# A change to a kernel

A Trainium2 kernel in Tile. Each change is traced through the code before it is run; then its result is given, and at the end why.

## The inputs

From the reference program:

~~~python
D_MODEL = 1024
BATCH = 1
SEQ = 1024
DEPTH = 1
D_RNN = D_MODEL
RNN_BLOCKS = 8
RNN_BLOCK_W = D_RNN // RNN_BLOCKS
CONV_RNN = 4
RG_LRU_C = 8.0
DIFF_HEADS = 4
DIFF_HEAD_DIM = 64
DIFF_QK = DIFF_HEADS * 2 * DIFF_HEAD_DIM
DIFF_WIDTH = DIFF_HEADS * 2 * DIFF_HEAD_DIM
FOX_HEADS = 8
FOX_HEAD_DIM = 64
FOX_WIDTH = FOX_HEADS * FOX_HEAD_DIM
N_BUCKETS = 32
MAX_EXACT = N_BUCKETS // 2
MAX_DISTANCE = 128
Q_BLOCK = 128
D_FF = ((8 * D_MODEL // 3 + 127) // 128) * 128
CONV_FFN = 3
N_BRANCH = 3
EPS = 1e-6
IN_WIDTHS = (D_RNN, D_RNN, DIFF_QK, DIFF_QK, DIFF_WIDTH, FOX_WIDTH, FOX_WIDTH, FOX_WIDTH, FOX_HEADS, N_BRANCH * D_MODEL)
N_IN = int(sum(IN_WIDTHS))
IN_SPLITS = tuple(int(v) for v in np.cumsum(IN_WIDTHS)[:-1])
MIX_WIDTH = 2 * D_MODEL
SSD_WIDTH = MIX_WIDTH // 2
SSD_HEAD_DIM = 64
SSD_HEADS = SSD_WIDTH // SSD_HEAD_DIM
SSD_GROUPS = 2
SSD_HEADS_PER_GROUP = SSD_HEADS // SSD_GROUPS
SSD_STATE = 128
SSD_CONV = 4
SSD_CHUNK = 128
HGRN_WIDTH = MIX_WIDTH // 4
def setup_inputs(seed=0):
    out = dict(first_inputs(seed))
    for name, value in second_inputs(seed + 1).items():
        if name != "x":
            out[name + "_2"] = value
    return out
def setup_inputs(seed=0):
    import zlib
    import numpy as np
    out = dict(_drawn_inputs(seed))
    spreads = {}
    factors = {'rg_b_r': 64.0,
     'rg_b_i': 55.795,
     'diff_lq1': 8.0,
     'diff_subln_g': 4.408,
     'gate_b': 8.0,
     'norm2_g': 4.648,
     'ffn_conv_b': 4.464,
     'ssd_d_2': 2.671}
    for name, (base, spread) in spreads.items():
        noise = np.random.default_rng([zlib.crc32(name.encode()), seed]).standard_normal(out[name].shape)
        drawn = base * np.exp(spread * noise) if base else spread * noise
        out[name] = __import__('jax').numpy.asarray(drawn.astype(out[name].dtype))
    for name, factor in factors.items():
        out[name] = (out[name] * factor).astype(out[name].dtype)
    return out
~~~

## The kernel

This version passes the check below. Parts that the changes do not touch are left out, as marked.

~~~python
import math
from contextlib import ExitStack, contextmanager
from itertools import chain, islice
import numpy as np
import concourse.bass as bass
import concourse.tile as tile
from concourse import mybir
F32 = mybir.dt.float32
F32R = mybir.dt.float32r
I32 = mybir.dt.int32
AF = mybir.ActivationFunctionType
ALU = mybir.AluOpType
AX = mybir.AxisListType
PSUM = bass.MemoryType.PSUM
DRAM = bass.MemoryType.DRAM
P = 128
T = 1024
NT = 8
D = 1024
# ... lines 20 to 31 left out
        return math.trunc(v / q) * q
    a = cut(math.pi / 2, 11)
    b = cut(math.pi / 2 - a, 11)
    return a, b, math.pi / 2 - a - b
def constants():
    i = np.arange(P)
    oh = np.zeros((32, T), np.float32)
    for n in range(T):
        oh[bucket(T - 1 - n), n] = 1.0
    mk = np.zeros((7, P, P), np.int32)
    for lv in range(7):
        b = 64 >> lv
        mk[lv] = (i[:, None] // (2 * b) == i[None, :] // (2 * b)) & (i[:, None] % (2 * b) < b) & (i[None, :] % (2 * b) >= b)
    eye = np.eye(P, dtype=np.float32)
    return {
        "ident": eye,
        "onehot": oh,
        "flip": np.ascontiguousarray(eye[::-1]),
        "cmask": np.where(i[:, None] >= i[None, :], 0.0, 1e30).astype(np.float32),
        "hmask": mk,
        "triu": np.where(i[:, None] <= i[None, :], 0.0, -3e38).astype(np.float32),
    }
class K:
    def __init__(s, tc, I, C, ctx):
        s.tc, s.nc, s.I, s.C, s.ctx = tc, tc.nc, I, C, ctx
        pool = lambda name, bufs, **k: ctx.enter_context(tc.tile_pool(name=name, bufs=bufs, **k))
        s.cst = pool("cst", 1)
        s.small = pool("small", 4)
# ... lines 60 to 84 stand in the diff
        for c in main:
            owed += c * ratio
            while owed > 0:
                got = next(fill, None)
                if got is None:
                    break
                owed -= got
        for _ in fill:
            pass
    def consts(s):
        nc = s.nc
        s.ident = s.cst.tile([P, P], F32, name="ident")
        s.mh = s.cst.tile([P, 1], F32, name="mh")
        nc.gpsimd.memset(s.mh, -0.5)
        s.one = s.cst.tile([P, 1], F32, name="one")
        nc.gpsimd.memset(s.one, 1.0)
    VEC = [
        ("rnn_conv_w", 32), ("rnn_conv_b", 8), ("rg_b_r", 8), ("rg_b_i", 8), ("rg_a", 8),
        ("gate_b", 24), ("diff_subln_g", 1),
        ("ffn_conv_w", 132), ("ffn_conv_b", 44),
        ("ssd_conv_w_2", 48), ("ssd_conv_b_2", 12), ("ssd_norm_w_2", 8), ("hgrn_norm_w_2", 4),
        ("s5_norm_w_2", 4), ("hgrn_lower_bounds_2", 4), ("s5_glu_b_2", 8), ("s5_d_2", 4),
    ]
    def vectors(s, vp):
        nc = s.nc
        rows = sum(r for _, r in s.VEC)
        nb = (rows + P - 1) // P
        s.cv = s.cst.tile([P, nb * P], F32, name="cv")
        s.col = {}
        raw = vp.tile([P, nb, P], F32, name="vraw")
        nc.gpsimd.memset(raw, 0.0)
        at = 0
# ... lines 117 to 128 left out
        for b in range(nb):
            t = s.tt()
# ... lines 131 to 136 left out
        raw = s.wp.tile(shape, F32, name=s.nm("wr"), tag="wr", bufs=s.NW[0])
        s.nc.sync.dma_start(out=raw, in_=src)
        return raw
    def wload(s, src, shape, raw=None):
        raw = raw or s.wraw(src, shape)
        hi = s.wp.tile(shape, F32R, name=s.nm("wh"), tag="wh", bufs=s.NW[1])
        lo = s.wp.tile(shape, F32R, name=s.nm("wl"), tag="wl", bufs=s.NW[2])
        return s.split(raw, hi, lo, s.weng)
    NW = (3, 4, 4)
    def wc(s, src, c0, n=P, raw=None):
        return s.wload(src[:, :, c0 : c0 + n], [P, src.shape[1], n], raw)
# ... lines 148 to 162 left out
        ps = ps[:, half * 512 : half * 512 + 512]
# ... lines 164 to 168 left out
    def proj_c(s, ps, w, H, m=P):
# ... lines 170 to 181 left out
    def proj_cy(s, ps, w, H, m=P):
# ... lines 183 to 186 left out
            for f, h, l in ((slice(0, 512), H[0], H[2]), (slice(512, 1024), H[1], H[3])):
                s.mm(ps[:m, f], a, h[:, k, :], k == 0, False)
                s.mm(ps[:m, f], a, l[:, k, :], False, False)
                s.mm(ps[:m, f], b, h[:, k, :], False, k == nk - 1)
            if k % 2:
                yield 2.6
    def proj_t(s, ps, w, H, t):
        h, l = (H[0], H[2]) if t < 4 else (H[1], H[3])
        c = (t % 4) * P
        for i, (k, whi, wlo) in enumerate(w):
            st, sp = i == 0, i == len(w) - 1
            a, b = h[:, k, c : c + P], l[:, k, c : c + P]
            s.mm(ps, a, whi, st, False)
            s.mm(ps, a, wlo, False, False)
            s.mm(ps, b, whi, False, sp)
    def slot(s, b=False, shape=(P, 8, 512)):
        return (s.hb if b else s.hp).tile(list(shape), F32R, name=s.nm("H"), tag="H")
    def newH(s):
        return [s.slot() for _ in range(4)]
    def rstd(s, ss, n, cols=1):
        nc = s.nc
        v = s.small.tile([P, cols], F32, name=s.nm("var"), tag=f"var{cols}")
        r = s.small.tile([P, cols], F32, name=s.nm("rstd"), tag=f"rstd{cols}")
        nc.gpsimd.tensor_scalar(out=v, in0=ss, scalar1=1.0 / n, scalar2=EPS, op0=ALU.mult, op1=ALU.add)
        for c in range(cols):
            nc.gpsimd.tensor_tensor(out=r[:, c : c + 1], in0=v[:, c : c + 1], in1=s.mh, op=ALU.pow)
        return r
    def to_H(s, xn, H, t, new=None):
# ... lines 215 to 221 stand in the diff
            for k in range(n):
                nc.tensor.transpose(ps[:, k * P : (k + 1) * P], xn[:, (k0 + k) * P : (k0 + k + 1) * P], s.ident)
            ps = ps.rearrange("p (k c) -> p k c", c=P)
            o = hi[:, k0 : k0 + n, c : c + P]
            nc.scalar.activation(o, ps, AF.Copy)
            nc.vector.tensor_tensor(out=lo[:, k0 : k0 + n, c : c + P], in0=ps, in1=o.bitcast(F32), op=ALU.subtract)
    def bcast(s, pool, src, n, name, bufs=1):
        t = pool.tile([P, n], F32, name=s.nm(name), tag=name, bufs=bufs)
        s.nc.sync.dma_start(out=t, in_=src.partition_broadcast(P))
        return t
    def norm(s, xt, G, pool, tag="xn", bufs=2):
        nc = s.nc
        xn = pool.tile([P, D], F32, name=s.nm("xn"), tag=tag, bufs=bufs)
        ss = s.sm("ssq")
        nc.scalar.activation(xn, xt, AF.Square, accum_out=ss)
        r = s.rstd(ss, D)
        nc.vector.scalar_tensor_tensor(out=xn, in0=xt, scalar=r, in1=G, op0=ALU.mult, op1=ALU.mult)
        return xn
    def stage_h1(s, p, bias):
        nc = s.nc
        w_in = s.I["w_in"][0].rearrange("(k p) c -> p k c", p=P)
        H = s.newH()
        G = None
        s.pre = []
        for t in range(NT):
            xt = p.tile([P, D], F32, name=s.nm("x"), tag="x", bufs=4)
            nc.sync.dma_start(out=xt, in_=s.I["x"][0, t * P : (t + 1) * P, :])
            if t == 0:
                nc.sync.dma_start(out=s.ident, in_=s.C["ident"])
                G = s.bcast(p, s.I["norm1_g"][0], D, "g1")
            if t == 4:
                s.pre = [(s.pp(), s.wc(w_in, j * P)) for j in range(2)]
            if t in (4, 5):
                s.proj_h(*s.pre[t - 4], H, 0)
            s.to_H(s.norm(xt, G, p, "xn", 4), H, t, s.tt if t > 4 and t % 2 else s.pp)
            if t in (1, 3):
                next(bias, None)
        for ps, w in s.pre:
            s.proj_h(ps, w, H, 1)
        return H
    def gates(s, p, H, out):
        nc = s.nc
        w_in = s.I["w_in"][0].rearrange("(k p) c -> p k c", p=P)
        gb = s.cst.tile([P, 24], F32, name="gbh")
        nc.vector.tensor_scalar(out=gb, in0=s.cv[:, s.col["gate_b"] : s.col["gate_b"] + 24], scalar1=0.5, scalar2=None, op0=ALU.mult)
        for j in range(24):
            w = s.wc(w_in, 5128 + j * P)
            ps = s.pp()
            yield from s.proj_cy(ps, w, H)
            g = p.tile([P, T], F32, name=s.nm("g"), tag="g", bufs=2)
            nc.scalar.activation(g, ps, AF.Tanh, bias=gb[:, j : j + 1], scale=0.5)
            nc.sync.dma_start(out=out[j], in_=g)
            yield 0.0
    def rnn(s, p, H, out, gates):
        nc = s.nc
        w_in = s.I["w_in"][0].rearrange("(k p) c -> p k c", p=P)
        v = lambda n: p.tile([P, 8], F32, name=n, bufs=1)
        av = s.cv[:, s.col["rg_a"] : s.col["rg_a"] + 8]
        sp = s.softplus(av, -1.0, lambda: p.tile([P, 8], F32, name=s.nm("sp"), tag=s.nm("sp")))
        nsp8, sp8 = v("nsp8"), v("sp8")
        nc.vector.tensor_scalar(out=sp8, in0=sp, scalar1=8.0, scalar2=None, op0=ALU.mult)
        nc.vector.tensor_scalar(out=nsp8, in0=sp, scalar1=-8.0, scalar2=None, op0=ALU.mult)
        gw = []
        for n in ("rg_w_r", "rg_w_i"):
            raw = p.tile([P, 8, P], F32, name=n + "raw", tag="a2", bufs=1)
            nc.sync.dma_start(out=raw, in_=s.I[n][0].rearrange("n c d -> c n d"))
            gw.append(s.split(raw, p.tile([P, 8, P], F32R, name=n + "h", bufs=1), p.tile([P, 8, P], F32R, name=n + "l", bufs=1)))
        big = lambda n, b, dt=F32: p.tile([P, T], dt, name=s.nm(n), tag=n, bufs=b)
        def conv(j):
            if j < 2:
                ps = s.pre[j][0]
            else:
                ps = s.pp()
                s.proj_c(ps, s.wc(w_in, j * P), H)
# ... lines 296 to 302 left out
        def ri(j, x):
            res = []
            for (wh, wl), bias in zip(gw, ("rg_b_r", "rg_b_i")):
                ps = s.pp()
# ... lines 307 to 328 left out
        def gate(j, r, h):
            ps = s.pp()
            s.proj_c(ps, s.wc(w_in, 1024 + j * P), H)
# ... lines 332 to 335 left out
        for g in range(5):
# ... lines 337 to 342 left out
            if g == 0:
                for _ in islice(gates, 5):
                    pass
# ... lines 346 to 374 left out
    def lam_and_bias(s, p, TBd):
# ... lines 376 to 382 left out
        for hf in range(2):
            t = s.tt()
# ... lines 385 to 391 left out
        for h in range(4):
# ... lines 393 to 396 left out
            for hf in range(2):
                t = s.tt()
# ... lines 399 to 414 left out
    def qk(s, p, w, H, scale, tag, res):
        nc = s.nc
        ps = s.pp()
# ... lines 418 to 421 left out
        for c, (r, o) in enumerate((halves, halves[::-1])):
            if l is not None:
                nc.scalar.activation(h[o, c, :], ps[r], AF.Copy, scale=scale)
            nc.scalar.activation(h[r, c, :], ps[r], AF.Copy, scale=scale)
            nc.vector.scalar_tensor_tensor(out=h[o, c, :] if l is None else l[r], in0=ps[r], scalar=scale, in1=h[r, c, :].bitcast(F32), op0=ALU.mult, op1=ALU.subtract)
        res.append((h, l))
    def att_proj(s, p, H, u, R):
        w_in = s.I["w_in"][0].rearrange("(k p) c -> p k c", p=P)
        base, i = (2048, u) if u < 4 else (3584, u - 4)
        res = []
        yield from s.qk(p, s.wc(w_in, base + i * P), H, -0.125, "q", res)
        yield from s.qk(p, s.wc(w_in, base + 512 + i * P), H, 1.0, "k", res)
        q, k = res
        if u % 2 == 0:
            s.V = [p.tile([P, NT, P], F32, name=s.nm("v"), tag="v", bufs=3) for _ in range(2)]
            w = s.wt(w_in, base + 1024 + i * P)
            for t in range(0, NT, 2):
                ps = s.pp()
# ... lines 440 to 455 left out
    def transpose_row(s, pt, w, nk):
        nc = s.nc
        for b0 in range(0, nk // P, 4):
            nb = min(4, nk // P - b0)
            t = s.tt()
            for b in range(nb):
                nc.tensor.transpose(t[:, b * P : b * P + P], w[:, (b0 + b) * P : (b0 + b + 1) * P], s.ident)
            t3 = t.rearrange("p (b c) -> p b c", c=P)
            if b0 == 0:
                nc.scalar.activation(pt[:, b0 : b0 + nb, :], t3[:, :nb, :], AF.Copy)
            else:
                nc.vector.tensor_copy(pt[:, b0 : b0 + nb, :], t3[:, :nb, :])
    def sm(s, n):
        return s.small.tile([P, 1], F32, name=s.nm(n), tag=n)
    def diff_steps(s, p, R, u, tb, nlam, g8, out):
        nc = s.nc
        q, k, v = R[u]
        def first(i, res):
            nk = (i + 1) * P
            E, S = [], []
            for c in range(2):
                ps = s.ss()
# ... lines 478 to 491 left out
        def second(i, e, r0, res):
# ... lines 493 to 495 left out
            o = s.tt()
            for b in range(i + 1):
                nc.tensor.matmul(out=o[:, :P], lhsT=pt[:, b, :], rhs=v[:, b, :], start=b == 0, stop=b == i)
            ob = p.tile([P, P], F32, name=s.nm("ob"), tag="ob", bufs=2)
            ssq = s.sm("ssqo")
            nc.scalar.activation(ob, o[:, :P], AF.Square, scale=r0, accum_out=ssq)
            rs = s.rstd(ssq, P)
            nc.vector.tensor_scalar(out=ob, in0=o[:, :P], scalar1=r0, scalar2=rs, op0=ALU.mult, op1=ALU.mult)
            res += [i, ob]
            yield 0.22 * (i + 1)
        def third(i, ob):
            t = s.tt()
            nc.tensor.transpose(t[:, :P], ob, s.ident)
# ... lines 509 to 528 left out
    def fox_forget(s, p, gp, H, out):
        nc = s.nc
        w_in = s.I["w_in"][0].rearrange("(k p) c -> p k c", p=P)
        ps = s.pp()
        s.proj_c(ps, s.wc(w_in, 5120, 8), H, 8)
# ... lines 534 to 539 left out
        rows = d.rearrange("h (c t) -> (h c) t", t=P)
        nc.sync.dma_start(out=d, in_=z)
        parts = wide()[:64].rearrange("p (n t) -> p n t", t=P)
        at = iter(range(NT))
        take = lambda: parts[:, next(at), :]
        x = take()
        nc.sync.dma_start(out=x, in_=rows)
# ... lines 547 to 553 left out
    def fox_steps(s, p, R, u, mask, csum, out):
# ... lines 555 to 557 left out
        for a in range(2):
            nb = p.tile([P, T], F32, name=s.nm("nb"), tag="nb", bufs=2)
            nc.sync.dma_start(out=nb, in_=csum[(u - 4) * 2 + a].partition_broadcast(P))
            nc.vector.tensor_scalar(out=nb, in0=nb, scalar1=-1.0, scalar2=None, op0=ALU.mult)
            NB.append(nb)
        def first(i, out):
            nk = (i + 1) * P
            res = []
            for a in range(2):
                ps = s.ss()
# ... lines 568 to 580 left out
            out += [i, res]
        def second(i, res, out):
            ob = p.tile([P, P], F32, name=s.nm("ob"), tag="ob", bufs=2)
            pts = []
            for e, _ in res:
                pt = p.tile([P, NT, P], F32, name=s.nm("pt"), tag="pt", bufs=2)
                s.transpose_row(pt, e, (i + 1) * P)
                pts.append(pt)
                yield 0.11 * (i + 1)
            o = s.tt()
            for a, (pt, (_, r0)) in enumerate(zip(pts, res)):
                oa = o[:, a * 64 : a * 64 + 64]
                for b in range(i + 1):
                    nc.tensor.matmul(out=oa, lhsT=pt[:, b, :], rhs=v[:, b, a * 64 : a * 64 + 64], start=b == 0, stop=b == i)
                nc.vector.tensor_scalar(out=ob[:, a * 64 : a * 64 + 64], in0=oa, scalar1=r0, scalar2=None, op0=ALU.mult)
                yield 0.22 * (i + 1)
            out += [i, ob]
        def third(i, ob):
            t = s.tt()
            nc.tensor.transpose(t[:, :P], ob, s.ident)
            yT = p.tile([P, P], F32, name=s.nm("yT"), tag="yT", bufs=2)
            nc.scalar.activation(yT, t[:, :P], AF.Copy)
            nc.sync.dma_start(out=out[:, i * P : i * P + P], in_=yT)
        yield from s.stages(first, second, third)
    def stage_branches(s, YR, YD, YF, G, MR, TBd):
        nc = s.nc
        GATES = (4, 3, 4, 2, 4, 3, 3, 0)
        with ExitStack() as x:
# ... lines 609 to 615 stand in the diff
                    s.vectors(vp)
                    for _ in bias:
                        pass
                gates = s.gates(gp, H, G)
# ... lines 620 to 626 stand in the diff
                g8 = c1.tile([P, 1], F32, name="g8")
                nc.vector.tensor_scalar(out=g8, in0=s.vec("diff_subln_g"), scalar1=1.0 - (0.8 - 0.6 * math.exp(0.0)), scalar2=None, op0=ALU.mult)
                p = x.enter_context(s.tc.tile_pool(name="att", bufs=1))
                s.pend = [None, None]
                R = {}
                for _ in s.att_proj(p, H, 0, R):
                    pass
                for u in range(8):
                    if u < 4:
                        tb = p.tile([P, T], F32, name=s.nm("tb"), tag="nb", bufs=2)
                        nc.sync.dma_start(out=tb, in_=TBd[u])
                        main = s.diff_steps(p, R, u, tb, s.nlam, g8, YD[u])
                    else:
                        main = s.fox_steps(p, R, u, mask, csum, YF[u - 4])
                    if u == 7:
                        main = chain(main, s.behind(), s.behind())
                    def fill():
                        if u == 1:
                            yield s.fox_forget(p, gp, H, csum)
                        if u < 7:
                            yield from s.att_proj(p, H, u + 1, R)
                        yield from islice(gates, 5 * GATES[u])
                        if u == 7:
                            yield from s.merge_rnn(gp, G, YR, YD, MR)
                    n = 10.4 * (GATES[u] + (2 if u < 7 else 8) + (2 if u in (1, 3, 5) else 0) + (1 if u == 1 else 0))
                    s.weave(main, fill(), n / (24.0 if u < 4 else 36.0))
    def merge_rnn(s, p, G, YR, YD, MR):
        nc = s.nc
# ... lines 655 to 662 left out
        for d in range(NT):
            w = s.wc(src, d * P)
            g = big()
            nc.sync.dma_start(out=g, in_=G[d])
            ps = s.pp()
# ... lines 668 to 671 left out
    def load_Y(s, p, Y, bufs):
        y4 = [s.slot(False, (P, 2, 4, 512)) for _ in range(2)]
# ... lines 674 to 680 left out
    def merge(s, p, m, G, MR, Yt, YF, M):
        nc = s.nc
        nk = 4
        for b, wn in enumerate(("w_br_diff", "w_br_fox"), 1):
# ... lines 685 to 689 left out
            for d in range(NT):
                w = s.wc(src, d * P)
                g = p.tile([P, T], F32, name=s.nm("gl"), tag="g", bufs=3)
                nc.sync.dma_start(out=g, in_=G[b * 8 + d])
                if b == 1:
                    nc.sync.dma_start(out=m[:, d, :], in_=MR[d])
                ps = s.pp()
# ... lines 697 to 705 left out
    def wout(s, p, M, x2, H):
# ... lines 707 to 711 left out
        for c in range(2):
            w = s.wt(src, c * 256)
            for t in range(0, NT, 4):
                ps = s.pp().rearrange("p (t c) -> p t c", c=256)
# ... lines 716 to 721 left out
        xn = None
        late = []
        for t in range(NT):
            if t < NT:
                ps = s.pp()
# ... lines 727 to 729 left out
            if t:
                if t % 4 == 1:
                    H[t // 4], H[2 + t // 4] = (s.slot() for _ in range(2))
                if t < NT - 1:
                    s.to_H(xn, H, t - 1)
            if t < NT - 2:
                xn = s.norm(x2[:, t, :], G2, p, "g", 3)
            else:
                late.append(s.norm(x2[:, t, :], G2, s.wp, "wr", s.NW[0]))
# ... lines 739 to 742 left out
    def defer(s, H, late):
        def rest(new):
            for t, xn in enumerate(late, NT - len(late)):
                s.to_H(xn, H, t, new)
        s.rest = rest
    def stage_ffn(s, H, x2, x3, H3out=True):
# ... lines 749 to 752 left out
        with ExitStack() as x:
            p = x.enter_context(s.tc.tile_pool(name="ff", bufs=2))
# ... lines 755 to 757 left out
            def ups(g):
                act = s.slot(True, (P, 2, 2, T))
                for j in range(2):
                    f = 2 * g + j
                    U = []
                    for off in (0, NF):
                        ps = s.pp()
                        if f == off:
                            w = s.wc(up, 0, P, s.raw)
                            s.proj_h(ps, w, H, 0)
                            s.rest(s.ss)
                            s.proj_h(ps, w, H, 1)
                        else:
                            s.proj_c(ps, s.wc(up, (off + f) * P), H)
# ... lines 772 to 782 left out
            def downs(gs, acts):
# ... lines 784 to 787 left out
                rows, late = [], []
                for t in range(NT):
                    ps = s.ss()
# ... lines 791 to 801 left out
                    if last:
                        if t % 4 == 2:
                            H3[t // 4], H3[2 + t // 4] = (s.slot() for _ in range(2))
                        if t > 1:
                            s.to_H(rows[t - 2], H3, t - 2)
                        xf = s.norm(x2[:, t, :], Gf, p, "u", 4)
                        nc.sync.dma_start(out=x3[t], in_=xf)
                        if t < NT - 2:
                            rows.append(s.norm(xf, Gp, p, "u", 4))
                        else:
                            late.append(s.norm(xf, Gp, s.wp, "wr", s.NW[0]))
# ... lines 813 to 836 left out
    def ts(s, out, a, s1, op0, s2=None, op1=None):
        if op1 is None:
# ... lines 839 to 925 left out
    def s5_prep(s, p):
        nc = s.nc
        I = s.I
        new = lambda n, sh, tag=None: p.tile([P] + sh, F32, name="p_" + n, tag="p_" + (tag or n))
# ... lines 930 to 932 left out
        lr, li = new("lr", [16]), new("li", [16])
        for i, o in enumerate((lr, li)):
            t = s.pp()
# ... lines 936 to 938 left out
        step = new("step", [16])
# ... lines 940 to 942 left out
        br, bi = new("br", [16, 16], "W0"), new("bi", [16, 16], "W1")
        for o, n in ((br, "s5_b_re_2"), (bi, "s5_b_im_2")):
            nc.sync.dma_start(out=o, in_=I[n][0].rearrange("(q g) p h -> (g p) q h", g=2))
        cr, nci = new("cr", [16, 16]), new("nci", [16, 16])
        craw = new("craw", [4, 2, 64], "st")
        for o, n, sign in ((cr, "s5_c_re_2", 1.0), (nci, "s5_c_im_2", -1.0)):
# ... lines 949 to 951 left out
            t = s.pp()
# ... lines 953 to 959 left out
        mag, ang = new("mag", [16]), new("ang", [16])
# ... lines 961 to 965 left out
        PR, PI_ = new("PR", [16, 9]), new("PI", [16, 9])
        tm = new("tm", [16, 9])
# ... lines 968 to 978 left out
        f1, f2 = new("f1", [16]), new("f2", [16])
        for i in range(9):
            a, b = (new(n, [16], t) for n, t in zip((f"ph{i}", f"pi{i}"), (("nr", "den"), ("t1", "cor"), (None, None))[min(i, 2)]))
# ... lines 982 to 989 left out
        TB = [[new(f"T{k}{j}", [16, n]) for j in range(2)] for k, n in enumerate((16, 8))]
# ... lines 991 to 998 left out
        nr, den, cor, coi, t1 = (new(n, [16]) for n in ("nr", "den", "cor", "coi", "t1"))
# ... lines 1000 to 1014 left out
        bbr, bbi = new("bbr", [16, 16]), new("bbi", [16, 16])
        tb = new("tb", [16, 16], "tw")
        bq = lambda X: X.unsqueeze(2).to_broadcast([P, 16, 16])
        s.cmul(bbr, bbi, bq(cor), bq(coi), br, bi, tb)
        zero = new("zero", [7 * 16], "tw")
# ... lines 1020 to 1023 left out
        def products(part):
# ... lines 1025 to 1031 left out
            CA = [p.tile([P, 2, 9, 16], F32, name=s.nm("p_CA"), tag=f"p_CA{j}") for j in range(2)]
# ... lines 1033 to 1042 left out
        W, CA = products(0)
        yield 0.3
        for part in range(8):
# ... lines 1046 to 1049 left out
            t = s.pp()
# ... lines 1051 to 1056 left out
            t = s.pp()
# ... lines 1058 to 1063 left out
            TC = [p.tile([P, 2, 8, 16], F32, name=s.nm("p_TC"), tag=f"p_W{j}") for j in range(2)]
# ... lines 1065 to 1074 left out
            if part < 7:
                W, CA = products(part + 1)
            yield 0.3
            yield 0.3
    def s5_core(s, p, H, YH, YL):
        nc = s.nc
        w_in = s.I["w_in_2"][0].rearrange("(k p) c -> p k c", p=P)
# ... lines 1082 to 1084 left out
        def front(i):
            ps = s.pp()
            w = s.wc(w_in, 4624 + i * P, P, s.raw if i == 0 else None)
# ... lines 1088 to 1102 left out
        def core(i, UT):
            G, CA, TC = four("G", [2, 4, P], "GK", 2), four("CA", [2, 4, P], "CA"), four("TC", [2, 4, P], "TC")
            for o, d in ((G, s.s5G), (CA, s.s5CA), (TC, s.s5T)):
                nc.sync.dma_start(out=o, in_=d[i])
            xx = [s.tt(), s.tt()]
            for q in range(4):
                for g2 in range(2):
                    r = slice(g2 * 64, g2 * 64 + 64)
                    for j in range(2):
                        nc.tensor.matmul(out=xx[j][r, q * P : q * P + P], lhsT=G[:, j, q, r], rhs=UT[:, 2 * q + g2, :], start=True, stop=True)
# ... lines 1113 to 1135 left out
        def back(i, UT, KI, CA, S):
            ysb = four("ysb", [8, P], "a", 3)
            for g2 in range(2):
                t = s.tt()
# ... lines 1140 to 1171 left out
    def s5_gate(s, H, gate):
        w_in = s.I["w_in_2"][0].rearrange("(k p) c -> p k c", p=P)
        for c in range(2):
            w = s.wt(w_in, 5136 + c * 256)
            for t in range(0, NT, 2):
                ps = s.tt().rearrange("p (t c) -> p t c", c=256)
# ... lines 1178 to 1181 left out
    def s5_glu(s, p, gate, YH, YL, MIX):
        nc = s.nc
        I = s.I
# ... lines 1185 to 1188 left out
        for t in range(NT):
            ps = s.pp()
# ... lines 1191 to 1202 left out
            ss = s.sm("ssq")
            nc.scalar.activation(v[:, 512:], v[:, :512], AF.Square, accum_out=ss)
            r = s.rstd(ss, 512)
            nc.vector.scalar_tensor_tensor(out=v[:, :512], in0=v[:, :512], scalar=r, in1=W5, op0=ALU.mult, op1=ALU.mult)
            nc.sync.dma_start(out=MIX[t][:, 1536:2048], in_=v[:, :512])
    def stage_hgrn(s, H, MIX):
        nc = s.nc
        I = s.I
        w_in = I["w_in_2"][0].rearrange("(k p) c -> p k c", p=P)
        with ExitStack() as x:
            c1 = x.enter_context(s.tc.tile_pool(name="hgc", bufs=1))
            p = x.enter_context(s.tc.tile_pool(name="hg", bufs=1))
# ... lines 1215 to 1229 left out
            def front(hd):
                ps = s.pp()
                s.proj_c(ps, s.wc(w_in, 2576 + hd * P), H)
# ... lines 1233 to 1235 left out
                ps = s.pp()
                s.proj_c(ps, s.wc(w_in, 3088 + hd * P), H)
# ... lines 1238 to 1246 left out
            def values(hp):
                out = []
                for c0, func in ((3600, AF.Copy), (4112, AF.Silu)):
                    w = s.wt(w_in, c0 + hp * 256)
                    dst = p.tile([P, NT, 256], F32, name=s.nm("vg"), tag=f"vg{c0}", bufs=s.nvg)
                    for t in range(NT):
                        ps = s.pp()
# ... lines 1254 to 1259 left out
            def levels(hd):
# ... lines 1261 to 1263 left out
                for c in range(0, NT, 4):
                    t = s.tt()
# ... lines 1266 to 1270 left out
                for lv in range(7):
# ... lines 1272 to 1281 left out
                    for c in range(0, NT, 4):
                        t = s.tt()
# ... lines 1284 to 1288 left out
            def across(hd):
                q, k, cum, A = QK.pop(hd)
# ... lines 1291 to 1301 left out
                for c in range(0, NT, 4):
                    t = s.tt()
# ... lines 1304 to 1307 left out
                ob = p.tile([P, NT, P], F32, name=s.nm("ob"), tag="ob")
                S = None
                for c in range(NT):
                    vc = V[:, c, :]
                    o = s.tt()
# ... lines 1313 to 1315 left out
                    if c < NT - 1:
                        st = s.tt()
# ... lines 1318 to 1324 left out
                    ss = s.sm("ssq")
                    nc.scalar.activation(ob[:, c, :], o[:, :P], AF.Square, accum_out=ss)
                    r = s.rstd(ss, P)
                    nc.vector.scalar_tensor_tensor(out=ob[:, c, :], in0=o[:, :P], scalar=r, in1=GS[:, c, :], op0=ALU.mult, op1=ALU.mult)
                    yield 0.8
                nc.sync.dma_start(out=MIX[:, :, 1024 + hd * P : 1024 + hd * P + P].rearrange("t p d -> p t d"), in_=ob)
            s.nvg = 1
            for _ in front(0):
                pass
            z = s.ssd_z(p, H, s.z_d)
            for _ in islice(z, 6):
                pass
            s.weave(levels(0), values(0), 42.0 / 16)
            s.weave(across(0), front(1), 21.0 / 7)
            s.weave(levels(1), chain(front(2), s.ssd_dt(p, H, s.CL, s.CD, s.ac_d)), 31.0 / 16)
            s.weave(across(1), islice(z, 6), 15.0 / 7)
            s.weave(levels(2), values(1), 42.0 / 16)
            s.weave(across(2), front(3), 21.0 / 7)
            s.weave(levels(3), islice(z, 8), 21.0 / 16)
            s.weave(across(3), z, 12.0 / 7)
    def ssd_z(s, p, H, z_d):
        w_in = s.I["w_in_2"][0].rearrange("(k p) c -> p k c", p=P)
        for c in range(4):
            w = s.wt(w_in, c * 256)
            for t in range(NT):
                ps = s.pp()
# ... lines 1351 to 1353 left out
                s.nc.sync.dma_start(out=z_d[t][:, c * 256 : c * 256 + 256], in_=zt)
                yield 2.6
    def ssd_xbc(s, p, H, xs_d, bc_d, bt_d):
        nc = s.nc
        w_in = s.I["w_in_2"][0].rearrange("(k p) c -> p k c", p=P)
        for j in range(12):
            ps = s.pp()
            w = s.wc(w_in, 1024 + j * P)
# ... lines 1362 to 1369 left out
            if j >= 8:
                nc.sync.dma_start(out=bc_d[:, :, j - 8, :].rearrange("c p t -> p c t"), in_=xc.rearrange("p (c t) -> p c t", t=P))
            if j < 10:
                xt = p.tile([P, NT, P], F32, name=s.nm("sxt"), tag="sxt", bufs=2)
                for c in range(0, NT, 4):
                    t = s.tt()
                    for q in range(4):
                        nc.tensor.transpose(t[:, q * P : q * P + P], xc[:, (c + q) * P : (c + q + 1) * P], s.ident)
                    nc.scalar.activation(xt[:, c : c + 4, :], t.rearrange("p (a b) -> p a b", b=P), AF.Copy)
                o = xs_d[:, :, j * P : j * P + P] if j < 8 else bt_d[:, :, (j - 8) * P : (j - 7) * P]
                nc.sync.dma_start(out=o.rearrange("t p d -> p t d"), in_=xt)
            yield 11.0
    def ssd_dt(s, p, H, CL, CD, ac_d):
        nc = s.nc
        w_in = s.I["w_in_2"][0].rearrange("(k p) c -> p k c", p=P)
        new = lambda n, sh: p.tile(sh, F32, name="dt_" + n)
        ps = s.pp()
        s.proj_c(ps, s.wc(w_in, 2560, 16), H, 16)
        z16 = new("z16", [16, T])
# ... lines 1389 to 1391 left out
        z = new("z", [P, P])
        nc.sync.dma_start(out=z, in_=zd)
        col = new("col", [16, 2])
        nc.sync.dma_start(out=col[:, 0:1], in_=s.I["ssd_dt_bias_2"].rearrange("o h -> h o"))
        nc.sync.dma_start(out=col[:, 1:2], in_=s.I["ssd_a_log_2"].rearrange("o h -> h o"))
        rep = new("rep", [16, 16, NT])
        nc.vector.tensor_copy(rep, s.ident[:16, :16].unsqueeze(2).to_broadcast([16, 16, NT]))
        t = s.tt()
        nc.tensor.matmul(out=t[:, :2], lhsT=rep.rearrange("p h c -> p (h c)"), rhs=col, start=True, stop=True)
        ba = new("ba", [P, 2])
        nc.vector.tensor_copy(ba, t[:, :2])
        a = new("a", [P, 1])
# ... lines 1404 to 1406 left out
        dt = s.softplus(z, 1.0, lambda: new(s.nm("sp"), [P, P]))
        ac, de, ea = new("ac", [P, P]), new("de", [P, P]), new("ea", [P, P])
        s.ts(de, dt, a, ALU.mult)
        nc.vector.tensor_tensor_scan(ac, s.one.to_broadcast([P, P]), de, 0.0, ALU.mult, ALU.add)
        nc.sync.dma_start(out=ac_d, in_=ac)
# ... lines 1412 to 1414 left out
        t = s.tt()
        for i, X in enumerate((dt, ac, de, ea)):
            nc.tensor.transpose(t[:, i * P : i * P + P], X, s.ident)
        nc.vector.tensor_copy(CL.rearrange("p i c -> p (i c)"), t)
        nc.vector.tensor_copy(z, ea[:, P - 1 : P].to_broadcast([P, P]))
        t = s.tt()
        nc.tensor.matmul(out=t[:, :P], lhsT=z, rhs=s.ident, start=True, stop=True)
        nc.vector.tensor_copy(CD, t[:, :P])
        yield 8.0
    def ssd_chunks(s, p, CL, CD, ac_d, xs_d, z_d, bc_d, bt_d, MIX):
        nc = s.nc
        I = s.I
        big = lambda n, b: p.tile([P, 1024], F32, name=s.nm(n), tag=n, bufs=b)
        hc = lambda X: X.rearrange("p (h c) -> p h c", c=NT)
        col = lambda i, c, n: hc(CL[:, i, :])[:, :, c].unsqueeze(2).to_broadcast([P, 16, n])
        h3 = lambda X, n: X.rearrange("p (h n) -> p h n", n=n)
        cs = {}
        def load(c):
            BC = p.tile([P, 4, P], F32, name=s.nm("sBC"), tag="sBC", bufs=2)
            nc.sync.dma_start(out=BC, in_=bc_d[c])
            M = p.tile([P, 16, P], F32, name=s.nm("sM"), tag="sM", bufs=2)
            nc.sync.dma_start(out=M, in_=ac_d.rearrange("(h c) t -> c h t", c=NT)[c].partition_broadcast(P))
            xs, zt = big("sxs", 2), big("szt", 2)
            nc.sync.dma_start(out=xs, in_=xs_d[c])
            Bt = p.tile([P, 256], F32, name=s.nm("sBt"), tag="sBt", bufs=2)
            nc.sync.dma_start(out=Bt, in_=bt_d[c])
            nc.sync.dma_start(out=zt, in_=z_d[c])
            return M, BC, xs, Bt, zt
        def bc(BC):
            t = s.tt()
# ... lines 1445 to 1449 left out
        def prep(c, SC, M, BC, xs, Bt, zt):
            for h in range(16):
                nc.vector.scalar_tensor_tensor(out=M[:, h, :], in0=M[:, h, :], scalar=hc(CL[:, 1, :])[:, h, c : c + 1], in1=tri, op0=ALU.add, op1=ALU.min)
# ... lines 1453 to 1463 left out
        d16 = s.bcast(p, I["ssd_d_2"][0], 16, "sd")
# ... lines 1465 to 1469 left out
        for c in range(NT):
# ... lines 1471 to 1473 left out
            yd = s.ss()
# ... lines 1475 to 1481 left out
            if c:
                yo = s.ss()
# ... lines 1484 to 1492 left out
            if c < NT - 1:
                st = s.ss()
# ... lines 1495 to 1499 left out
                else:
                    nc.gpsimd.tensor_tensor(out=h3(H2, 64), in0=h3(Hs, 64), in1=hc(CD)[:, :, c].unsqueeze(2).to_broadcast([P, 16, 64]), op=ALU.mult)
# ... lines 1502 to 1505 left out
            ss = s.small.tile([P, 2], F32, name=s.nm("ssq2"), tag="ssq2")
            for g in range(2):
                nc.scalar.activation(zt[:, g * 512 : g * 512 + 512], y[:, g * 512 : g * 512 + 512], AF.Square, accum_out=ss[:, g : g + 1])
            r = s.rstd(ss, 512, 2)
# ... lines 1510 to 1512 left out
            nc.sync.dma_start(out=MIX[c][:, 0:1024], in_=y)
            s.ssd_done = c + 1
            yield 0.0
    def mix_rows(s, p, MIX, k0, ts, Mx):
        for t in ts:
            assert k0 or t < s.ssd_done
            row = p.tile([P, D], F32, name=s.nm("mrow"), tag="mrow", bufs=2)
            s.nc.sync.dma_start(out=row, in_=MIX[t][:, k0 * P : k0 * P + D])
            if t % 4 == 0:
                Mx[t // 4], Mx[2 + t // 4] = (s.slot() for _ in range(2))
            s.to_H(row, Mx, t)
            yield 0.9
    def out_part(s, p, MIX, acc_d, Mx2):
        src = s.I["w_out_2"][0].rearrange("(k p) c -> p k c", p=P)
        Mx = [None] * 4
        for c in range(4):
            w = s.wt(src[:, 8:16, :], c * 256)
            for t in range(0, NT, 2):
                if c == 0:
                    yield from s.mix_rows(p, MIX, 8, (t, t + 1), Mx)
                if c == 3 and t >= 4:
                    yield from s.mix_rows(p, MIX, 0, (t - 4, t - 3), Mx2)
                ps = s.tt().rearrange("p (t c) -> p t c", c=256)
                for q in range(2):
                    s.proj_t(ps[:, q, :], w, Mx, t + q)
                o = p.tile([P, 2, 256], F32, name=s.nm("ao"), tag="ao", bufs=2)
                s.nc.scalar.activation(o, ps, AF.Copy)
                s.nc.sync.dma_start(out=acc_d[t : t + 2, :, c * 256 : c * 256 + 256].rearrange("t p c -> p t c"), in_=o)
                yield 5.2
        yield from s.mix_rows(p, MIX, 0, range(4, 7), Mx2)
    def stage_out(s, p, MIX, acc_d, x3, out, Mx):
        nc = s.nc
        src = s.I["w_out_2"][0].rearrange("(k p) c -> p k c", p=P)
        acc = p.tile([P, NT, D], F32, name="oacc", bufs=1)
        def first(c, w, ts):
            for t in ts:
                ps = s.tt().rearrange("p (t c) -> p t c", c=256)
                for q in range(2):
                    s.proj_t(ps[:, q, :], w, Mx, t + q)
                o = acc[:, t : t + 2, c * 256 : c * 256 + 256]
                s.add(o, ps, o)
        w = [s.wt(src[:, 0:8, :], c * 256) for c in (0, 1)]
        for t in range(NT):
            nc.sync.dma_start(out=acc[:, t, :], in_=acc_d[t])
        Gp = s.bcast(p, s.I["post_norm_w_2"][0], D, "gpost")
        for ts in ((0, 2), (4,), (6,)):
            for c in range(2):
                first(c, w[c], ts)
            if ts[0] == 0:
                for _ in s.mix_rows(p, MIX, 0, (7,), Mx):
                    pass
        w = [s.wt(src[:, 0:8, :], c * 256) for c in (2, 3)]
        for t in range(NT):
            xt = p.tile([P, D], F32, name=s.nm("x3"), tag="x3", bufs=2)
            nc.sync.dma_start(out=xt, in_=x3[t])
            ps = s.tt()
            for c in range(2):
                s.proj_t(ps[:, c * 256 : c * 256 + 256], w[c], Mx, t)
            s.add(acc[:, t, 512:], ps, acc[:, t, 512:])
            y = p.tile([P, D], F32, name=s.nm("oy"), tag="oy", bufs=2)
            ss = s.sm("ssq")
            nc.scalar.activation(y, acc[:, t, :], AF.Square, accum_out=ss)
            r = s.rstd(ss, D)
            nc.vector.scalar_tensor_tensor(out=y, in0=acc[:, t, :], scalar=r, in1=Gp, op0=ALU.mult, op1=ALU.mult)
            s.add(y, y, xt)
            nc.sync.dma_start(out=out[t], in_=y)
    def block1(s, X3):
        YR = s.scratch("yr_d", [8, P, T])
        YD = s.scratch("yd_d", [4, P, T])
        YF = s.scratch("yf_d", [4, P, T])
        G = s.scratch("g_d", [24, P, T])
        MR = s.scratch("mr_d", [8, P, T])
        TBd = s.scratch("tb_d", [4, P, T])
        pool = lambda n, b=1: s.tc.tile_pool(name=n, bufs=b)
        s.stage_branches(YR, YD, YF, G, MR, TBd)
# ... lines 1588 to 1600 stand in the diff
        xs_d = s.scratch("xs_d", [NT, P, 1024])
        s.z_d = s.scratch("z_d", [NT, P, 1024])
        bc_d = s.scratch("bc_d", [NT, P, 4, P])
        bt_d = s.scratch("bt_d", [NT, P, 256])
# ... lines 1605 to 1611 stand in the diff
                    with pool("s5") as p:
                        core = s.s5_core(p, H, YH, YL)
                        with pool("sx") as px:
                            xbc = s.ssd_xbc(px, H, xs_d, bc_d, bt_d)
                            next(core)
                            s.rest(s.tt)
                            s.weave(islice(core, 13), xbc, 132.0 / 142)
                        pg = late.enter_context(s.tc.tile_pool(name="s5gt", bufs=1, side="right"))
                        gate = pg.tile([P, NT, 512], F32, name="s5gate")
                        s.weave(core, s.s5_gate(H, gate), 42.0 / 40)
                    with pool("s5g") as p:
                        s.s5_glu(p, gate, YH, YL, MIX)
# ... lines 1624 to 1639 stand in the diff
        s.s5_scratch()
        H = s.block1(X3)
        s.block2(H, X3, out)
NAMES = """x norm1_g w_in rnn_conv_w rnn_conv_b rg_w_r rg_b_r rg_w_i rg_b_i rg_a diff_lq1 diff_lk1 diff_lq2 diff_lk2
diff_subln_g rel_bias fox_b_f gate_b w_br_rnn w_br_diff w_br_fox w_out norm2_g ffn_up ffn_conv_w ffn_conv_b ffn_down
final_g pre_norm_w_2 post_norm_w_2 w_in_2 w_out_2 ssd_conv_w_2 ssd_conv_b_2 ssd_dt_bias_2 ssd_a_log_2 ssd_d_2
ssd_norm_w_2 hgrn_lower_bounds_2 hgrn_norm_w_2 s5_lambda_re_2 s5_lambda_im_2 s5_log_step_2 s5_b_re_2 s5_b_im_2
s5_c_re_2 s5_c_im_2 s5_d_2 s5_glu_w_2 s5_glu_b_2 s5_norm_w_2""".split()
def kernel(**inputs):
    import concourse.bacc as bacc
    from concourse.bass_utils import run_bass_kernel_spmd
    nc = bacc.Bacc("TRN2", target_bir_lowering=False, num_devices=1)
    arrays, I, C = {}, {}, {}
    for group, src in ((I, {n: inputs[n] for n in NAMES}), (C, constants())):
        for name, a in src.items():
            a = np.ascontiguousarray(a)
            full = ("in_" if group is I else "const_") + name
            arrays[full] = a
            group[name] = nc.dram_tensor(full, a.shape, mybir.dt.from_np(a.dtype), kind="ExternalInput").ap()
    out = nc.dram_tensor("out_0_dram", (1, T, D), F32, kind="ExternalOutput").ap()
    with tile.TileContext(nc) as tc:
        with ExitStack() as ctx:
            K(tc, I, C, ctx).run(out[0].rearrange("(t p) d -> t p d", p=P))
    r = run_bass_kernel_spmd(nc, [arrays], core_ids=[0])
    return r.results[0]["out_0_dram"]
~~~

## The check

Each version is built for the chip and then run in the instruction-level simulator with its race detector on. The run must end, and the outputs must be finite and agree with the reference within bounds. A version can fail by a data race, a semaphore race, a deadlock, NaN or inf, wrong values, a read of memory that it has not written, or a refusal by the build. The simulator fills memory that was never written with NaN and refuses most reads of bytes that still belong to an earlier tile. Tile gives a tile its slot at its first write; tiles of one tag take their slots in the order in which the code first writes them, while other ready work may be reordered; a deadlock over slots is found when the kernel is built.

## Change 1, to the kernel above

~~~diff
--- before.py
+++ after.py
@@ -60,25 +60,37 @@
         s.wp = pool("wp", 4)
         s.hp = pool("hp", 4)
         s.dram = pool("dram", 1, space=DRAM)
-        s.n = 0
-        s.weng = None
+        s.lower = pool("lower", 1, space=PSUM)
+        s.n = s.npp = 0
+        s.weng = s.single = None
+        s.rows = s.pp
     def nm(s, base):
         s.n += 1
         return f"{base}_{s.n}"
     def scratch(s, name, shape):
         return s.dram.tile(shape, F32, name=name, tag=name)
     @contextmanager
-    def banks(s, pp, ss, tt):
-        assert 2 * pp + 2 * ss + tt <= 8
-        s.nb = {"pp": pp, "ss": ss, "tt": tt}
-        with s.tc.tile_pool(name=s.nm("psum"), bufs=1, space=PSUM) as s.psum:
+    def banks(s, ss, tt):
+        assert 2 * ss + tt <= 4
+        with s.tc.tile_pool(name=s.nm("psum"), bufs=1, space=PSUM) as s.upper:
+            s.nss, s.ntt, s.lend = ss, tt, 0
             yield
+    def pair(s, pool, tag, n):
+        return pool.tile([P, 1024], F32, name=s.nm(tag), tag=tag, bufs=n)
     def pp(s):
-        return s.psum.tile([P, 1024], F32, name=s.nm("pp"), tag="pp", bufs=s.nb["pp"])
+        s.npp += 1
+        return s.pair(s.lower, "pp", 2) if s.npp % (2 + s.lend) < 2 else s.ss()
     def ss(s):
-        return s.psum.tile([P, 1024], F32, name=s.nm("ss"), tag="ss", bufs=s.nb["ss"])
+        return s.pair(s.upper, "ss", s.nss) if s.nss else s.pair(s.lower, "pp", 2)
     def tt(s):
-        return s.psum.tile([P, 512], F32, name=s.nm("tt"), tag="tt", bufs=s.nb["tt"])
+        if s.single is not None:
+            if not s.single:
+                ps = [s.pp(), s.pp()]
+                s.single = [None] * 4 + [p[:, h * 512 : h * 512 + 512] for p in ps for h in range(2)]
+            t = s.single.pop(0)
+            if t is not None:
+                return t
+        return s.upper.tile([P, 512], F32, name=s.nm("tt"), tag="tt", bufs=s.ntt)
     @staticmethod
     def weave(main, fill, ratio):
         owed = 0.0
@@ -215,7 +227,7 @@
         nc = s.nc
         hi, lo = (H[0], H[2]) if t < 4 else (H[1], H[3])
         c = (t % 4) * P
-        new = new or (s.pp if s.nb["pp"] else s.tt)
+        new = new or s.rows
         n = 4 if new == s.tt else 8
         for k0 in range(0, 8, n):
             ps = new()
@@ -609,7 +621,8 @@
             gp = x.enter_context(s.tc.tile_pool(name="gt", bufs=2))
             csum = s.scratch("csum", [8, T])
             pool = lambda n, b=1: s.tc.tile_pool(name=n, bufs=b)
-            with s.banks(3, 0, 2):
+            with s.banks(1, 2):
+                s.lend = 1
                 with pool("h1", 2) as p, pool("vecs") as vp, pool("lamb") as lp:
                     bias = s.lam_and_bias(lp, TBd)
                     H = s.stage_h1(p, bias)
@@ -620,7 +633,7 @@
                 with pool("rnn") as p:
                     for _ in s.rnn(p, H, YR, gates):
                         pass
-            with s.banks(2, 1, 2):
+                s.lend = 0
                 c1 = x.enter_context(s.tc.tile_pool(name="attc", bufs=1))
                 mask = c1.tile([P, P], F32, name="cmask")
                 nc.sync.dma_start(out=mask, in_=s.C["cmask"])
@@ -1588,13 +1601,14 @@
         with ExitStack() as x:
             s.hb = x.enter_context(pool("hb", 2))
             acc = x.enter_context(pool("x2p", 1)).tile([P, NT, T], F32, name="acc")
-            with s.banks(4, 0, 0):
+            with s.banks(2, 0):
+                s.lend = 2
                 M, H = [None] * 4, [None] * 4
                 with pool("s5p", 1) as sp, pool("mg", 1) as p:
                     s.weng = s.nc.gpsimd
                     s.weave(chain(s.merge(p, acc, G, MR, s.Yd, YF, M), s.wout(p, M, acc, H)), s.s5_prep(sp), 11 / 125.0)
-            s.weng = None
-            with s.banks(2, 2, 0):
+                s.weng = None
+                s.lend = 0
                 return s.stage_ffn(H, acc, X3)
     def block2(s, H, X3, out):
         MIX = s.scratch("mix_d", [NT, P, 2 * D])
@@ -1605,7 +1619,7 @@
         s.ac_d = s.scratch("ac_d", [P, P])
         acc_d = s.scratch("acc_d", [NT, P, D])
         pool = lambda n: s.tc.tile_pool(name=n, bufs=1)
-        with s.banks(2, 0, 4):
+        with s.banks(0, 4):
             with pool("s5y") as yp:
                 YH, YL = (yp.tile([P, 4, T], F32R, name=n) for n in ("s5yh", "s5yl"))
                 with ExitStack() as late:
@@ -1624,16 +1638,18 @@
             c1 = s.ctx.enter_context(pool("sdc"))
             s.CL, s.CD = c1.tile([P, 4, P], F32, name="sCL"), c1.tile([P, P], F32, name="sCD")
             s.stage_hgrn(H, MIX)
-        Mx = [None] * 4
-        with s.banks(0, 2, 4), pool("ob") as po:
-            with pool("sd") as p:
-                ssd = s.ssd_chunks(p, s.CL, s.CD, s.ac_d, xs_d, s.z_d, bc_d, bt_d, MIX)
-                fill = s.out_part(po, MIX, acc_d, Mx)
-                for _ in islice(fill, 6):
-                    pass
-                s.weave(ssd, fill, 84.0 / 59)
-        with s.banks(0, 0, 8), pool("ot") as p:
-            s.stage_out(p, MIX, acc_d, X3, out, Mx)
+            Mx = [None] * 4
+            s.rows = s.tt
+            with pool("ob") as po:
+                with pool("sd") as p:
+                    ssd = s.ssd_chunks(p, s.CL, s.CD, s.ac_d, xs_d, s.z_d, bc_d, bt_d, MIX)
+                    fill = s.out_part(po, MIX, acc_d, Mx)
+                    for _ in islice(fill, 6):
+                        pass
+                    s.weave(ssd, fill, 84.0 / 59)
+            s.single = []
+            with pool("ot") as p:
+                s.stage_out(p, MIX, acc_d, X3, out, Mx)
     def run(s, out):
         X3 = s.scratch("x3_d", [NT, P, D])
         s.consts()
~~~

### Trace

1. The diff, hunk by hunk.
- `__init__`: adds the PSUM pool `lower`, plus `npp`, `single` and `rows`.
- `banks(ss, tt)`: opens only the `upper` pool, at most 4 banks, and sets `lend` to 0.
- `pp()`: counts calls and returns tag "pp" in `lower` (2 pairs) or `ss()`.
- `ss()`: takes `upper` if `nss`, else a `lower` pair.
- `tt()`: may hand out halves of pairs through `single`.
- `to_H`: the default is now `s.rows`.
- Branches: `banks(3, 0, 2)` then `banks(2, 1, 2)` become one `banks(1, 2)`, with `lend` 1 and then 0.
- Merge and ffn: one `banks(2, 0)`, with `lend` 2 and then 0.
- block2: one `banks(0, 4)`, with `rows = s.tt` and later `single = []`.

2. PSUM space. A pair [P, 1024] F32 is 4096 bytes per partition, 2 banks. `lower` takes 2 × 2 = 4 banks. `upper` takes 1 × 2 + 2 = 4 in branches, 2 × 2 = 4 in merge and ffn, and 4 in block2. Each total is 8 banks, the size the Trainium skill's PSUM page gives. The space closes exactly.

3. Names. `lend`, `nss` and `ntt` are set in `banks` before its `yield`, so they exist before the first `pp()`. `s.rows = s.pp` is a bound method, and `n = 4 if new == s.tt else 8` compares bound methods by equality, so the widths stay right. `s.lend = 1` follows the entry of `banks`, so it is not overwritten. No missing name is found here.

4. Which tiles does stage_h1 get? Choice: `s.npp % (2 + s.lend) < 2`, with `s.npp += 1` first and modulus 3. A count with remainder 2 goes to `ss()`, which has `nss` = 1 slot. The first `pp()` of the program is in `stage_h1`: `consts` makes none, and the visible allocations of `lam_and_bias` use `s.tt()`. Its left-out lines cannot be checked; no printed line there takes a pair.
- t = 0: count 1, remainder 1, lower.
- t = 1: count 2, remainder 2, ss.
- t = 2: count 3, remainder 0, lower.
- t = 3: count 4, remainder 1, lower.
- All four are read by the Copy and the subtract in `to_H`, then freed.

5. t = 4: `s.pre = [(s.pp(), s.wc(w_in, j * P)) for j in range(2)]`. pre[0] is count 5, remainder 2: the only ss slot. pre[1] is count 6, remainder 0: lower. `s.proj_h(*s.pre[0], H, 0)` writes pre[0], so it takes the ss slot here, once t = 1's tile is released. Then `to_H` for t = 4 is count 7, remainder 1: lower. Its neighbours in lower are t = 3, already drained, and pre[1], first written at t = 5. Two slots suffice: one ends with pre[1], the other is released after t = 4's evacuation. Tag order (pre[1] was created before t = 4's tile, but written after it) does not bind, as slots go by first write.

6. t = 5: `proj_h` writes the first half of pre[1]. `to_H` uses `s.tt`, because `t > 4 and t % 2` holds, so the count stays 7. The tt tag has two slots, and its earlier users in `bias` are read out by their own code.

7. t = 6: the condition `t > 4 and t % 2` is false, so `new` is `s.pp`. Count 8, remainder 8 % 3 = 2, so `s.ss()`: a tile of tag "ss" in `upper`, with one slot. Who holds it? pre[0], from step 5. Can pre[0] be released by then? Its remaining accessors are:
- `for ps, w in s.pre: s.proj_h(ps, w, H, 1)`, after the loop, writing columns 512 to 1023;
- `ps = s.pre[j][0]` in `conv` of `rnn`, the reader, with j = 0.

The release of a tile depends on all its accessors, so the slot is free only after both.

8. Does the second half of pre[0] need t = 6? `to_H` for t >= 4 writes `hi, lo = (H[1], H[3])` at `c = (t % 4) * P`; for t = 6 that is columns 256 to 383. `proj_h` with half 1 produces the 512 output columns of `ps[:, half * 512 : half * 512 + 512]`. Its body at lines 164 to 168 is left out, but the counterpart `proj_cy` pairs `slice(512, 1024)` with H[1] and H[3] whole, and tokens 512 to 1023 of the projection cannot come from elsewhere. So that matmul reads what `to_H(6)` writes.

9. The chain closes on itself. The transposes of t = 6 wait for the ss slot. The slot waits for release of pre[0]. The release waits for the half-1 matmuls and the `conv(0)` read. Those matmuls wait for the Copy and subtract of t = 6, which read the tile its transposes fill. Could reordering help? No: these are data dependencies plus one slot, and t = 6's first write cannot move ahead of pre[0]'s under one tag, since tiles of a tag are first written in code order. The passing form had three pp slots in one tag: two held by pre and the third passed from t = 4 to t = 6. Here the free pair at t = 6 is in `lower`, yet the counter sends the request to `upper`.

10. Would a different starting count spare it? Should hidden lines call `pp()` before t = 4, the phase would shift; with pre at remainders 0 and 1 both lower slots would be held, and t = 4 would take ss, then t = 6 would need lower. With pre at 1 and 2, t = 4 takes lower and t = 6 wants the held lower or ss depending on phase: remainders run 1, 2, 0, 1, so lower, which has one slot still free. Only that phase passes; the visible code gives 2, 0, 1, 2, the bad one.

11. Remaining places, briefly. Merge with modulus 4 rotates lower, ss, ss, lower over pairs that each loop drains. In ffn `s.rest(s.ss)` has two upper pairs. In `ssd_chunks`, `s.ss()` with `nss` 0 shares two lower pairs, as many as before. In `stage_out`, `single` hands four upper tiles, then four halves of two lower pairs, eight as before; paired release couples halves, but every half is read in its own pass. None fails earlier than step 9.

12. Weighing. The cycle at t = 6 rests on counts 5 and 8 both having remainder 2, on a single ss slot, and on a dependence of pre[0] on t = 6. It is met on every schedule and in slot allocation at build time, before any value exists. The forecast is a deadlock over the ss slot in `stage_h1`.

Verdict before the run: it deadlocks (chance of passing: 4 in 100).

### Result

The version deadlocked.

~~~text
DeadlockException: Deadlock detected!
Tile ss_75_369 (needed by I-370, InstMatmult from kernel.py::235) is waiting for a slot of tag 'ss' of pool 'psum_1' (bufs=1); all of that tag's slots are held by ss_50_254.
Tile wh_126_724 (needed by I-726, InstActivation from kernel.py::167) is waiting for a slot of tag 'wh' of pool 'wp' (bufs=4); all of that tag's slots are held by wh_105_563, wh_119_660, wh_52_257, wh_56_264.
Tile wr_152_958 (needed by I-959, InstDMACopy from kernel.py::150) is waiting for a slot of tag 'wr' of pool 'wp' (bufs=3); all of that tag's slots are held by wr_125_722, wr_136_804, wr_140_862.
If the tiles on a line above must be live at the same time, raise bufs= for their tag or give some of them another tag.
  line 1676, in kernel: with tile.TileContext(nc) as tc:
~~~

## Trying a fix

Steps 5 to 9 found this fault. The first line's ss_50_254 is `pre[0]`; ss_75_369, wanted by I-370, is the pair of t = 6. The `wh` and `wr` lines are likely queued behind it. The pairs for t = 4 and t = 6 must avoid the one `ss` slot.

~~~diff
--- before.py
+++ after.py
@@ -263,5 +263,6 @@
                 G = s.bcast(p, s.I["norm1_g"][0], D, "g1")
             if t == 4:
-                s.pre = [(s.pp(), s.wc(w_in, j * P)) for j in range(2)]
+                s.lend = 0
+                s.pre = [(new(), s.wc(w_in, j * P)) for j, new in enumerate((s.ss, s.pp))]
             if t in (4, 5):
                 s.proj_h(*s.pre[t - 4], H, 0)
@@ -269,4 +270,5 @@
             if t in (1, 3):
                 next(bias, None)
+        s.lend = 1
         for ps, w in s.pre:
             s.proj_h(ps, w, H, 1)
~~~

`pre[0]` takes the `ss` slot by name and `pre[1]` one lower pair. With `lend` 0, t = 4 and t = 6 share the other lower pair, drained each time. `lend` 1 then restores the rotation for `rnn`, where count 8 asks for `ss`; `conv(0)` has likely read `pre[0]` by then. The space total stays 8 banks. The remaining risk is a hidden fault in `rnn` or in the unwritten last pairs of `single`. Chance of passing: 83 in 100.

The patched version passed the check.

The run confirms the cure: the patched version passed, though it was not run on a chip. "must avoid the one `ss` slot" holds only while `pre[0]` has that slot; with both `pre` tiles in lower pairs, `ss` could serve t = 4 and t = 6. That `conv(0)` reads first was a guess at left-out lines. Given up is the rotation over `ss` from t = 4 to the loop's end. `s.lend = 0` and the explicit `s.ss` were not tested apart.

## Why change 1 failed

The deciding rule, in the message and in the check's account, is that a tile waits for a slot of its own tag. A free pair under another tag does not help, and `pp()` picks a tag by call count, not by which slot is free.

Before the change `banks(3, 0, 2)` gave all three pairs the tag "pp", so any free one served t = 6.

On a chip. The build stops while the instructions are being ordered, so no program exists and nothing reaches a chip.

The trace in hindsight. Steps 5, 7, 8 and 9 decided it: counts 5 and 8, one ss slot, and the half-1 matmuls that need t = 6.

Step 10 is right where it says of pre at 1 and 2 "Only that phase passes": there pre holds one lower and the ss slot, t = 4 draws 0 and t = 6 draws 1, both lower. The patched version also puts one `pre` tile in the ss slot and one in lower, but with the two swapped, and in this loop it does not rely on the phase.

Steps 4 and 8 leaned on left-out lines of `lam_and_bias` and of `proj_h`; the tags in the message settle the count's phase.

To carry over. When one pool tag is split into several and a call counter chooses among them, list the tiles held across a loop and check that no later call in the loop is sent to a tag whose slots are all held by tiles whose last use needs the result of that call.
